# A change to a kernel

A Trainium2 kernel in raw Bass. Each change is traced through the code before it is run; then its result is given, and at the end why.

## The inputs

From the reference program:

~~~python
D_MODEL = 1024
BATCH = 1
SEQ = 512
DEPTH = 1
DEC_BATCH = 1
DEC_SEQ = 1024
PAST_LEN = 128
H_RET = 8
DK_RET = 64
DV_RET = 64
RET_CHUNK = 128
H_MLA = 4
MLA_Q_RANK = 256
MLA_KV_RANK = 128
MLA_NOPE = 128
MLA_ROPE = 64
MLA_V = 128
Q_BLOCK = 128
ROPE_BASE = 10000.0
D_MIX = H_RET * DV_RET + H_MLA * MLA_V
D_IN = 2 * H_RET * DK_RET + 2 * H_RET * DV_RET + MLA_Q_RANK + MLA_KV_RANK + MLA_ROPE
N_GROUPS = 4
EXPERTS_PER_GROUP = 8
N_EXPERTS = N_GROUPS * EXPERTS_PER_GROUP
TOP_K = 2
D_EXPERT = 512
MOE_BLOCK = 128
EPS = 1e-6
kernel_name = 'hymba_retnet_mla_hmoe_encoder'
_drawn_inputs = setup_inputs
def setup_inputs(seed: int = 0) -> dict:
    key = jax.random.key(seed)
    ks = jax.random.split(key, 20)
    f32 = jnp.float32
    nrm = lambda k, shape, scale: jax.random.normal(k, shape, f32) * scale
    base_decay = -(5.0 + jnp.arange(H_RET, dtype=f32)) * math.log(2.0)
    return {
        'x_prompt': nrm(ks[0], (BATCH, SEQ, D_MODEL), 1.0),
        'x_sample': nrm(ks[1], (DEC_BATCH, DEC_SEQ, D_MODEL), 1.0),
        'g_mix': 1.0 + nrm(ks[2], (DEPTH, D_MODEL), 0.01),
        'w_in': nrm(ks[3], (DEPTH, D_MODEL, D_IN), D_MODEL ** -0.5),
        'ret_log_decay': base_decay[None, None, :] + nrm(ks[4], (DEPTH, 2, H_RET), 0.1),
        'ret_gn_g': 1.0 + nrm(ks[5], (DEPTH, H_RET * DV_RET), 0.01),
        'mla_q_norm_g': 1.0 + nrm(ks[6], (DEPTH, MLA_Q_RANK), 0.01),
        'w_q_up': nrm(ks[7], (DEPTH, MLA_Q_RANK, H_MLA * (MLA_NOPE + MLA_ROPE)), MLA_Q_RANK ** -0.5),
        'mla_kv_norm_g': 1.0 + nrm(ks[8], (DEPTH, MLA_KV_RANK), 0.01),
        'w_kv_up': nrm(ks[9], (DEPTH, MLA_KV_RANK, H_MLA * (MLA_NOPE + MLA_V)), MLA_KV_RANK ** -0.5),
        'w_out': nrm(ks[10], (DEPTH, D_MIX, D_MODEL), D_MIX ** -0.5),
        'g_ffn': 1.0 + nrm(ks[11], (DEPTH, D_MODEL), 0.01),
        'w_router_group': nrm(ks[12], (DEPTH, D_MODEL, N_GROUPS), D_MODEL ** -0.5),
        'w_router_expert': nrm(ks[13], (DEPTH, D_MODEL, N_EXPERTS), D_MODEL ** -0.5),
        'w_exp_gate': nrm(ks[14], (DEPTH, N_EXPERTS, D_MODEL, D_EXPERT), D_MODEL ** -0.5),
        'w_exp_up': nrm(ks[15], (DEPTH, N_EXPERTS, D_MODEL, D_EXPERT), D_MODEL ** -0.5),
        'w_exp_down': nrm(ks[16], (DEPTH, N_EXPERTS, D_EXPERT, D_MODEL), D_EXPERT ** -0.5),
        'g_final': 1.0 + nrm(ks[17], (D_MODEL,), 0.01),
    }
def setup_inputs(seed=0):
    import zlib
    import numpy as np
    out = dict(_drawn_inputs(seed))
    spreads = {}
    factors = {'g_mix': 3.03,
     'ret_gn_g': 5.763,
     'mla_q_norm_g': 8.0,
     'mla_kv_norm_g': 7.256,
     'g_ffn': 3.097,
     'g_final': 5.744}
    for name, (base, spread) in spreads.items():
        noise = np.random.default_rng([zlib.crc32(name.encode()), seed]).standard_normal(out[name].shape)
        drawn = base * np.exp(spread * noise) if base else spread * noise
        out[name] = __import__('jax').numpy.asarray(drawn.astype(out[name].dtype))
    for name, factor in factors.items():
        out[name] = (out[name] * factor).astype(out[name].dtype)
    return out
~~~

## The kernel

This version passes the check below. Parts that the changes do not touch are left out, as marked.

~~~python
from contextlib import ExitStack
import numpy as np
import concourse.bass as bass
from concourse import mybir
F32 = mybir.dt.float32
F32R = mybir.dt.float32r
BF16 = mybir.dt.bfloat16
I32 = mybir.dt.int32
U32 = mybir.dt.uint32
ALU = mybir.AluOpType
ACT = mybir.ActivationFunctionType
AX = mybir.AxisListType
P = 128
D = 1024
KD = D // P
SEQS = ((0, 4), (4, 8))
TILES = 12
TOK = TILES * P
HR, DR = 8, 64
RW = HR * DR
HM, NOPE, ROPE, VD = 4, 128, 64, 128
QRANK, KVRANK = 256, 128
CW = QRANK + KVRANK + ROPE
# ... lines 24 to 27 left out
W_QN, W_KT, W_VT, W_QR, W_CAT = 0, 1024, 1536, 2048, 2560
class Steps:
    def __init__(self, eng, sem, per):
        self.eng, self.sem, self.per, self.base, self.n = eng, sem, per, 0, 0
# ... lines 32 to 44 left out
    for half in (0, 1):
        body(0, half, False)
    with eng.Fori(1, tiles // 2 - 1) as r:
        for half in (0, 1):
            body(r, half, False)
    for half in (0, 1):
        body(tiles // 2 - 1, half, half == 1)
def settle_waits(eng, tick):
    eng.sem_inc(tick, 1)
# ... lines 54 to 64 left out
def phase_sem(nc, sems, name):
    sems.append(nc.alloc_semaphore(name))
    return sems[-1]
def phase_project(nc, x_all, w_in, g_mix, g_q, g_kv, rope, ident_d, log_decay, gn_g, dist_d, index_d, span_d, mid, mixT, w_cat, absorb, shared):
    with ExitStack() as ctx:
        def sb(name, shape, dt=F32):
            return ctx.enter_context(nc.sbuf_tensor("a_" + name, shape, dt))
        sems = phase_sems(nc, ctx)
        def sem(name):
            return phase_sem(nc, sems, "a_" + name)
        N = TILES
        NST = 6
        HW = DR // 2
        w_hi = shared[:, 0:3 * KD * 512].rearrange("p (s k n) -> p s k n", s=3, k=KD)
        w_lo_rest = sb("w_lo", [P, 2, KD, 512], F32R)
        w_lo = [shared[:, 3 * KD * 512:4 * KD * 512].rearrange("p (k n) -> p k n", k=KD), w_lo_rest[:, 0], w_lo_rest[:, 1]]
        x_sb = sb("x_sb", [P, 2, D])
        xT_hi, xT_lo = sb("xT_hi", [P, 2, D], F32R), sb("xT_lo", [P, 2, D], F32R)
        late = sb("late", [P, NST, 512])
# ... lines 84 to 95 left out
        ident = sb("ident", [P, P])
        g_col, eps = sb("g_col", [P, KD]), sb("eps", [P, 1])
        index, rate, wk = sb("index", [P, 4]), sb("rate", [P, 2, HR]), sb("wk", [P, 2, HR])
        rate2, dec = sb("rate2", [P, HR]), sb("dec", [P, HR])
        ssq, root, rstd = sb("ssq", [P, N]), sb("root", [P, N]), sb("rstd", [P, N])
# ... lines 101 to 106 left out
        gate = [late[:, i] for i in range(2)]
# ... lines 108 to 110 left out
        junk = early[:, 0:512].bitcast(BF16)
# ... lines 112 to 125 left out
        s_const, s_tabs, s_eps, s_absorb = sem("const"), sem("tabs"), sem("eps"), sem("absorb")
        s_raw, s_raw2 = ([sem(f"{n}{i}") for i in range(NST)] for n in ("raw", "raw2_"))
        s_whi, s_wlo = sem("whi"), sem("wlo")
        s_x = [sem("x0"), sem("x1")]
        s_xt, s_hi, s_lo = sem("xt"), sem("hi"), sem("lo")
        s_sq, s_root, s_rstd = sem("sq"), sem("root"), sem("rstd")
        s_pv, s_vev, s_vm, s_vc = sem("pv"), sem("vev"), sem("vm"), sem("vc")
        s_pk, s_turn, s_krot, s_kw, s_kt, s_ktev = (sem(n) for n in ("pk", "turn", "krot", "kw", "kt", "ktev"))
        s_own, s_ownev, s_scan, s_zero = sem("own"), sem("ownev"), sem("scan"), sem("zero")
# ... lines 135 to 149 left out
        for first, tiles in SEQS:
# ... lines 151 to 243 left out
            def keep(t):
                pool.wait_ge(s_rtev, t + 1)
                pool.dma_start(mixT[t][:, 0:RW], retT).then_inc(s_rst, 16)
# ... lines 247 to 428 left out
            def square(t):
                act.wait_ge(s_x[t % 2], 16 * (t // 2 + 1))
                one = slice(t, t + 1)
                if t:
                    act.wait_ge(s_root, t)
                nc.scalar.activation(junk, x_sb[:, t % 2, :], ACT.Square, accum_out=ssq[:, one]).then_inc(s_sq, 1)
                act.wait_ge(s_sq, t + 1)
                nc.scalar.activation(root[:, one], ssq[:, one], ACT.Sqrt, bias=eps[:, 0:1],
                                     scale=1.0 / D).then_inc(s_root, 1)
# ... lines 438 to 796 left out
    first = table[k][c] * 512
    return shared[:, first:first + 512]
def phase_latent(nc, mid, w_cat, w_out, rope, ident_d, mixT, absorb, shared):
    SCALE = float(NOPE + ROPE) ** -0.5
    with ExitStack() as ctx:
        def sb(name, shape, dt=F32):
            return ctx.enter_context(nc.sbuf_tensor("c_" + name, shape, dt))
        sems = phase_sems(nc, ctx)
        def sem(name):
            return phase_sem(nc, sems, "c_" + name)
        ident = sb("ident", [P, P])
        angles = sb("angles", [P, TILES, 2, DR])
        work, late = sb("work", [P, 4096]), sb("late", [P, 3, 512])
        w_hi, w_lo = shared[:, 0:W_CAT], shared[:, W_CAT:2 * W_CAT]
# ... lines 811 to 836 left out
        s_whi, s_wlo, s_ohi, s_olo = sem("whi"), sem("wlo"), sem("ohi"), sem("olo")
# ... lines 838 to 873 left out
        def _(sp):
# ... lines 875 to 886 left out
            def keep_out(g):
                _, h, b = groups[g]
# ... lines 889 to 923 left out
        def _(pool):
            for t in range(TILES):
                pool.wait_ge(s_chi, t + 1)
                cols = slice(t * P, (t + 1) * P)
# ... lines 928 to 935 left out
        def _(pe):
# ... lines 937 to 950 left out
            def queries(g):
                _, h, b = groups[g]
# ... lines 953 to 958 left out
                cols = slice(b * 512, (b + 1) * 512)
# ... lines 960 to 964 left out
            def rotary(n):
# ... lines 966 to 975 left out
                for j in range(2):
                    for k in range(2):
                        cols = slice((2 * n + j) * P, (2 * n + j + 1) * P)
# ... lines 979 to 999 left out
            def fold(h, c):
# ... lines 1001 to 1007 left out
                rows = slice(W_VT + h * P, W_VT + (h + 1) * P)
                cols = slice(c * 512, (c + 1) * 512)
                three_passes(pe, pz[:], w_hi[:, rows], w_lo[:, rows], w_hi[:, cols], w_lo[:, cols],
                             True, True).then_inc(s_f, 1)
            def scores(u):
                s, h, b, j = units[u]
                g = u // 4
                first, tiles = SEQS[s]
# ... lines 1016 to 1041 left out
            def weigh(g, part):
                s, h, b = groups[g]
                first, tiles = SEQS[s]
# ... lines 1045 to 1112 left out
        def _(act):
            def split_tile(t):
                act.wait_ge(s_ct[t % 3], 16 * (t // 3 + 1))
                cols = slice(t * P, (t + 1) * P)
# ... lines 1117 to 1119 left out
            def take_m(c):
                act.wait_ge(s_m, c + 1)
                nc.scalar.activation(m_hi[:, c * 512:(c + 1) * 512], pt[:, c * 512:(c + 1) * 512], ACT.Copy,
                                     scale=SCALE).then_inc(s_mhi, 1)
# ... lines 1124 to 1162 left out
            def expo(u):
# ... lines 1164 to 1169 left out
                one = slice(u % 2, u % 2 + 1)
                nc.scalar.activation(p_sb[u % 2][:, 0:S], ps[u % 2][:, 0:S], ACT.Exp, bias=nmax[:, one],
                                     accum_out=total[:, one]).then_inc(s_exp, 1)
# ... lines 1173 to 1261 left out
        def _(dve):
            def take_m(c):
                cols = slice(c * 512, (c + 1) * 512)
# ... lines 1265 to 1318 left out
            def normalize(u):
                S = SEQS[units[u][0]][1] * P
                one = slice(u % 2, u % 2 + 1)
# ... lines 1322 to 1366 left out
            dve.wait_ge(s_whi, 1)
            nc.vector.tensor_tensor(w_lo[:, 0:W_VT], absorb[:], w_hi[:, 0:W_VT].bitcast(F32),
                                    ALU.subtract).then_inc(s_wlo, 1)
            dve.wait_ge(s_whi, 2)
            nc.vector.tensor_tensor(w_lo[:, W_VT:W_QR], w_raw[:, 0:512], w_hi[:, W_VT:W_QR].bitcast(F32),
                                    ALU.subtract)
            nc.vector.scalar_tensor_tensor(out=w_lo[:, W_QR:W_CAT], in0=w_raw[:, 512:1024], scalar=SCALE,
                                           in1=w_hi[:, W_QR:W_CAT].bitcast(F32), op0=ALU.mult,
                                           op1=ALU.subtract).then_inc(s_wlo, 1)
# ... lines 1376 to 1396 left out
NE, NG, EPG = 32, 4, 8
FE = 512
ROWS = TILES * P
MORE = 2 * ROWS // (P + 1)
# ... lines 1401 to 1403 left out
NOWHERE = 1 << 20
def raw_span(j):
    return slice(2048 * (j % 2), 2048 * (j % 2 + 1))
KB = 1024
SHARED_WORDS, SPLIT_WORDS, PLAIN_WORDS = 16384, 11264, 25536
class Map:
# ... lines 1410 to 1424 left out
    def add(self, shape, dt=F32):
# ... lines 1426 to 1431 left out
class Experts:
    def __init__(self, shared, split, plain, sem):
        halves = Map(split, 32 * KB)
        self.w_hi = [shared[:, m * 4096:(m + 1) * 4096] for m in range(3)]
        self.w_lo = [shared[:, 12288:16384], split[:, 0:4096], split[:, 4096:8192]]
        self.xT_hi, self.xT_lo = halves.add([P, D], F32R), halves.add([P, D], F32R)
        self.hT_hi, self.hT_lo = halves.add([P, FE], F32R), halves.add([P, FE], F32R)
        place = Map(plain, 84 * KB)
        self.raw = place.at([P, 3, 4096], F32, 0)
        self.y_sb = [place.at([P, D], F32, (48 + 4 * i) * KB) for i in range(2)]
        self.xg = [place.at([P, D], F32, (56 + 4 * i) * KB) for i in range(2)]
        self.act_g, self.h_sb = place.at([P, FE], F32, 80 * KB), place.at([P, FE], F32, 82 * KB)
        sb = place.add
        self.ident = sb([P, P])
        self.g_row, self.eps = sb([P, D]), sb([P, 1])
        self.lists = sb([P, NE, 2], I32)
# ... lines 1448 to 1454 stand in the diff
        self.s_raw = [sem(f"raw{j}") for j in range(6)]
# ... lines 1456 to 1471 stand in the diff
    with ExitStack() as ctx:
        def sem(name):
            return phase_sem(nc, sems, "d_" + name)
        halves, place = Map(split, 0), Map(plain, ex.end)
        sb = place.add
        blocks, n_pairs, raw = ex.blocks, ex.n_pairs, ex.raw
        mT_hi, mT_lo = halves.at([P, 2, D], F32R, 0), halves.at([P, 2, D], F32R, 8 * KB)
        x2, h_sb = place.at([P, 2, D], F32, 48 * KB), place.at([P, 2, D], F32, 56 * KB)
        mx, xr = place.at([P, 2, D], F32, 64 * KB), place.at([P, 2, D], F32, 72 * KB)
        hT = place.at([P, D], F32, 80 * KB)
        empty = place.at([P, NE * ROWS // P * 2], I32, 56 * KB)
        upto = place.at([P, MORE + AHEAD, NE], F32, 64 * KB)
        uses = place.at([P, MORE + AHEAD, NE], F32, 68 * KB)
        ident, g_row = ex.ident, ex.g_row
# ... lines 1486 to 1491 stand in the diff
        ssq, root, rstd = sb([P, 1]), sb([P, 1]), sb([P, 1])
        g8, g8max, e8 = sb([P, 8]), sb([P, 8]), sb([P, 8])
        g8i, e8i = sb([P, 8], U32), sb([P, 8], U32)
        gf, ef = sb([P, 1]), sb([P, 2])
        mask, pen, lem = sb([P, NE]), sb([P, NE]), sb([P, NE])
        hot = sb([P, 3, NE])
        seen = sb([P, NE])
        prod = sb([P, NE])
# ... lines 1500 to 1505 left out
        many_i, many, incl = sb([P, NE], I32), sb([P, NE]), sb([P, NE])
# ... lines 1507 to 1513 left out
        s_mhi, s_mlo, s_po, s_x2, s_sq, s_root, s_rstd, s_h = (
            sem(n) for n in ("mhi", "mlo", "po", "x2", "sq", "root", "rstd", "h"))
        s_ht, s_htev, s_r, s_rev, s_hot, s_pp, s_spot = (sem(n) for n in ("ht", "htev", "r", "rev", "hot", "pp", "spot"))
# ... lines 1517 to 1521 left out
        def _(sp):
            sp.dma_start(mx[:, 0, :], mixT[0]).then_inc(s_in[0], 16)
            sp.dma_start(xr[:, 0, :], x_all[0]).then_inc(s_xr[0], 16)
            sp.dma_start(ident[:], ident_d).then_inc(s_const, 16)
            sp.dma_start(route[:], route_d).then_inc(s_const, 16)
            sp.dma_start(g_row[:], g_ffn.partition_broadcast(P)).then_inc(s_const, 16)
# ... lines 1528 to 1531 left out
            def tile(r, half, last):
# ... lines 1533 to 1543 left out
                if isinstance(r, int) and t in (1, TILES - 2):
                    for j in range(3) if t == 1 else range(3, 6):
                        sp.dma_start(raw[:, j // 2, raw_span(j)],
                                     w_exp[j // 2][0][:, raw_span(j)]).then_inc(ex.s_raw[j], 16)
            pairs(sp, TILES, tile)
        @block.gpsimd
        def _(pool):
            nc.gpsimd.memset(eps[:], EPS).then_inc(s_init, 1)
            spare = empty[:].rearrange("p (m n a) -> p m n a", n=P, a=2)
# ... lines 1553 to 1563 left out
            def tile(r, half, last):
                t = 2 * r + half
                pool.wait_ge(s_x2, t + 1)
                settle_waits(pool, s_tick)
                pool.dma_start(x_mid[t], x2[:, half, :]).then_inc(s_keep[half], 16)
                pool.wait_ge(s_h, t + 1)
                settle_waits(pool, s_tick)
                pool.dma_start(h_rows[t], h_sb[:, half, :]).then_inc(s_keep[half], 16)
                if not (isinstance(t, int) and t == 0):
                    enter(t - 1, 1 - half)
            def enter(t, half):
                pool.wait_ge(s_spot, t + 1)
                settle_waits(pool, s_tick)
                for c in range(2):
                    pool.indirect_dma_start(out=table, out_offset=bass.IndirectOffsetOnAxis(
                        ap=spot_i[:, half, c:c + 1], axis=0), in_=entry[:, half, c, :],
                        in_offset=None).then_inc(s_tab[half], 16)
            pairs(pool, TILES, tile)
            enter(TILES - 1, 1)
            for half in range(2):
                pool.wait_ge(s_keep[half], 16 * TILES)
                pool.wait_ge(s_tab[half], 16 * TILES + 16 * half)
        @block.tensor
        def _(pe):
            def project(t, half):
                pe.wait_ge(s_mlo, t + 1)
                pe.wait_ge(s_x2, t - 1 if not isinstance(t, int) else max(0, t - 1))
                for b in range(2):
                    for k in range(KD):
                        rows = slice(k * P, (k + 1) * P)
# ... lines 1594 to 1599 left out
            def place_in_queue(t):
                pe.wait_ge(s_hot, t + 1)
                pe.matmul(pp[:, 0:NE], before, hot[:, 2, :], start=True, stop=False)
                pe.matmul(pp[:, 0:NE], ones, seen[:], start=False, stop=True).then_inc(s_pp, 1)
# ... lines 1604 to 1629 left out
        def _(act):
            def split(t, r, half):
                act.wait_ge(s_in[half], 16 * (r + 1))
                act.wait_ge(s_po, t - 1 if not isinstance(t, int) else max(0, t - 1))
                nc.scalar.copy(mT_hi[:, half, :], mx[:, half, :]).then_inc(s_mhi, 1)
# ... lines 1635 to 1642 left out
            def tile(r, half, last):
# ... lines 1644 to 1650 left out
                nc.scalar.activation(root[:], ssq[:], ACT.Sqrt, bias=eps[:], scale=1.0 / D).then_inc(s_root, 1)
# ... lines 1652 to 1658 left out
            act.wait_ge(s_po, TILES)
# ... lines 1660 to 1662 left out
        def _(dve):
            def split(t, half):
                dve.wait_ge(s_mhi, t + 1)
                nc.vector.tensor_tensor(mT_lo[:, half, :], mx[:, half, :], mT_hi[:, half, :].bitcast(F32),
                                        ALU.subtract).then_inc(s_mlo, 1)
# ... lines 1668 to 1702 left out
            def tile(r, half, last):
# ... lines 1704 to 1708 left out
                nc.vector.tensor_tensor(x2[:, half, :], po[half], xr[:, half, :], ALU.add).then_inc(s_x2, 1)
                dve.wait_ge(s_root, t + 1)
                nc.vector.reciprocal(rstd[:], root[:]).then_inc(s_rstd, 1)
                dve.wait_ge(s_rstd, t + 1)
                nc.vector.scalar_tensor_tensor(out=h_sb[:, half, :], in0=x2[:, half, :], scalar=rstd[:, 0:1],
                                               in1=g_row[:], op0=ALU.mult, op1=ALU.mult).then_inc(s_h, 1)
# ... lines 1715 to 1720 left out
                settle_waits(dve, s_tock)
                steps.chain(nc.vector.max(g8max[:], g8[:]))
                settle_waits(dve, s_tock)
# ... lines 1724 to 1731 left out
                settle_waits(dve, s_tock)
                steps.chain(nc.vector.max(e8[:], lem[:]))
                settle_waits(dve, s_tock)
# ... lines 1735 to 1739 left out
                nc.vector.tensor_tensor(hot[:, 2, :], hot[:, 0, :], hot[:, 1, :], ALU.add).then_inc(s_hot, 1)
# ... lines 1741 to 1745 left out
            dve.wait_ge(s_spot, TILES)
# ... lines 1747 to 1749 left out
        def count_blocks(dve):
# ... lines 1751 to 1758 left out
                                               step_no[:].unsqueeze(2).broadcast_to(shape), ALU.is_le))
            nc.vector.tensor_reduce(who[:], upto[:], AX.X, ALU.add)
            tail.chain(nc.vector.tensor_tensor(uses[:], upto[:], many[:].unsqueeze(1).broadcast_to(shape), ALU.mult))
            nc.vector.tensor_reduce(gone[:], uses[:], AX.X, ALU.add)
            tail.chain(nc.vector.tensor_scalar(who[:], who[:], float(NE - 1), None, ALU.min))
            tail.chain(nc.vector.tensor_tensor(base[:], step_no[:], gone[:], ALU.subtract))
            tail.chain(nc.vector.tensor_scalar(base[:], base[:], 1.0, float(P), ALU.add, ALU.mult))
            nc.vector.tensor_copy(blocks[:, 0, NE:], who[0:1, :])
            nc.vector.tensor_scalar(blocks[:, 1, NE:], base[0:1, :], float(ROWS - P), None, ALU.min)
# ... lines 1768 to 1774 stand in the diff
    with ExitStack() as ctx:
        def sem(name):
            return phase_sem(nc, sems, "e_" + name)
        ident, w_hi, w_lo, raw = ex.ident, ex.w_hi, ex.w_lo, ex.raw
        lists, late, code, xg, y_sb, gate = ex.lists, ex.late, ex.code, ex.xg, ex.y_sb, ex.gate
        xT_hi, xT_lo, act_g, h_sb = ex.xT_hi, ex.xT_lo, ex.act_g, ex.h_sb
        hT_hi, hT_lo, g_row, eps = ex.hT_hi, ex.hT_lo, ex.g_row, ex.eps
        ssq, root, rstd = ex.ssq, ex.root, ex.rstd
        blocks, n_pairs = ex.blocks, ex.n_pairs
        x_sum = [raw[:, t // 4, (t % 4) * D:(t % 4 + 1) * D] for t in range(TILES)]
        junk = act_g[:].bitcast(BF16)
        py, px = acc[:, 0:1024], acc[:, 2048:3072]
        pg, pu, ph = acc[:, 1024:1536], acc[:, 1536:2048], acc[:, 3072:3584]
        s_const = sem("const")
        s_raw, s_whi, s_wlo = ex.s_raw, ex.s_whi, ex.s_wlo
        s_xt, s_xhi, s_xlo = sem("xt"), sem("xhi"), sem("xlo")
        s_lists, s_copied, s_coded = sem("lists"), sem("copied"), sem("coded")
        s_late, s_xg, s_store = ([sem(f"{n}{i}") for i in range(2)] for n in ("late", "xg", "store"))
        s_gate, s_up, s_y = ex.s_gate, ex.s_up, ex.s_y
        s_silu, s_h, s_ht, s_hhi, s_hlo = (sem(n) for n in ("silu", "h", "ht", "hhi", "hlo"))
        s_ya, s_yd = sem("ya"), sem("yd")
# ... lines 1796 to 1811 stand in the diff
            sp.dma_start(g_row[:], g_final.partition_broadcast(P)).then_inc(s_const, 16)
            def load(n, e, pieces):
                for j in pieces:
                    sp.wait_ge(s_wlo[j], n)
                    sp.dma_start(raw[:, j // 2, span(j)], w_exp[j // 2][e][:, span(j)]).then_inc(s_raw[j], 16)
# ... lines 1817 to 1823 stand in the diff
                        load(n, n, range(4))
# ... lines 1825 to 1843 stand in the diff
            by_place = table.rearrange("(r x) a -> r (x a)", x=NE)
            def gather_rows(half, index):
                pool.indirect_dma_start(out=xg[half][:], out_offset=None, in_=h_rows,
                                        in_offset=bass.IndirectOffsetOnAxis(ap=index, axis=0),
                                        bounds_check=ROWS - 1, oob_is_err=False).then_inc(s_xg[half], 16)
            def add_rows(n, half, index):
                pool.wait_ge(s_ya, n + 1)
                pool.wait_ge(s_yd, n + 1)
                settle_waits(pool, s_tick)
                pool.indirect_dma_start(out=x_rows, out_offset=bass.IndirectOffsetOnAxis(ap=index, axis=0),
                                        in_=y_sb[half][:], in_offset=None, bounds_check=ROWS - 1,
                                        oob_is_err=False, compute_op=ALU.add).then_inc(s_store[half], 16)
            def list_late(half, n):
                row = pool.value_load(blocks[0:1, 1, bass.ds(n, 1)], min_val=0, max_val=ROWS - P)
                e = pool.value_load(blocks[0:1, 0, bass.ds(n, 1)], min_val=0, max_val=NE - 1)
                pool.dma_start(late[half][:], by_place[bass.ds(row, P), bass.ds(2 * e, 2)]).then_inc(s_late[half], 16)
            pool.dma_start(lists.rearrange("p e a -> p (e a)"), by_place[0:P, :]).then_inc(s_lists, 16)
            pool.wait_ge(s_lists, 16)
# ... lines 1862 to 1899 stand in the diff
                    pool.wait_ge(s_xt, 2 * n + 2)
# ... lines 1901 to 1909 stand in the diff
                for j in range(4):
                    k = 4 * b + j
                    ins = pe.transpose(px[:, k * P:(k + 1) * P], xg[half][:, k:D:KD], ident[:])
                ins.then_inc(s_xt, 1)
            def take_in(m, acc, n):
                for k in range(KD):
                    if k % 4 == 0:
                        pe.wait_ge(s_wlo[2 * m + k // 4], n + 1)
                    rows, cols = slice(k * P, (k + 1) * P), slice(k * FE, (k + 1) * FE)
# ... lines 1919 to 1929 stand in the diff
                    for b in range(2):
                        rows, cols = slice(k * P, (k + 1) * P), slice(k * D + b * 512, k * D + (b + 1) * 512)
                        ins = three_passes(pe, py[:, b * 512:(b + 1) * 512], hT_hi[:, rows], hT_lo[:, rows],
                                           w_hi[2][:, cols], w_lo[2][:, cols], k == 0, k == KF - 1)
                return ins
            def turn_hidden(n):
                pe.wait_ge(s_h, n + 1)
                pe.wait_ge(s_hlo, n)
                for k in range(KF):
                    ins = pe.transpose(ph[:, k * P:(k + 1) * P], h_sb[:, k:FE:KF], ident[:])
                ins.then_inc(s_ht, 1)
# ... lines 1941 to 1968 stand in the diff
                    nc.scalar.copy(xT_hi[:, b * 512:(b + 1) * 512], px[:, b * 512:(b + 1) * 512]).then_inc(s_xhi, 1)
            def take_y(n, r, half):
                act.wait_ge(s_y, n + 1)
                act.wait_ge(s_copied, n + 1)
# ... lines 1973 to 1986 stand in the diff
                    split(0, n)
                rows_hi(n)
                if again:
                    split(1, n)
                    split(2, n)
                    split(3, n)
                if isinstance(r, int):
                    if n:
                        late(0, True)
                else:
                    take_y(n - 2, r - 1, half)
# ... lines 1998 to 2021 stand in the diff
                    dve.wait_ge(s_xhi, 2 * n + b + 1)
                    nc.vector.tensor_tensor(xT_lo[:, cols], px[:, cols], xT_hi[:, cols].bitcast(F32),
                                            ALU.subtract).then_inc(s_xlo, 1)
            def take_y(n, r, half):
                dve.wait_ge(s_y, n + 1)
                dve.wait_ge(s_copied, n + 1)
                dve.wait_ge(s_store[half], 16 * r)
                nc.vector.tensor_scalar(y_sb[half][:, 512:1024], py[:, 512:1024], gate[half][:, 0:1], None,
                                        ALU.mult).then_inc(s_yd, 1)
            nc.vector.memset(eps[:], EPS).then_inc(s_eps, 1)
            def hidden(n):
# ... lines 2033 to 2044 stand in the diff
                    split(0, n)
                    hidden(n - 1)
                rows_lo(n)
                if again:
                    split(1, n)
                    split(2, n)
                    split(3, n)
                else:
                    count_blocks(dve)
                if isinstance(r, int):
                    if n:
                        late(0)
# ... lines 2057 to 2076 stand in the diff
    ang = pos[:, None] * inv[None, :]
    cos, sin = np.cos(ang), np.sin(ang)
    rope = np.stack([np.concatenate([cos, cos], 1), np.concatenate([-sin, sin], 1)], 1)
    j, i = np.arange(P)[:, None], np.arange(P)[None, :]
    n = np.arange(P)
    return {
        "rope": rope.reshape(TILES, P, 2, DR).astype(np.float32),
        "ident": np.eye(P, dtype=np.float32),
        "dist": np.stack([np.maximum(i - j, 0), np.maximum(j - i, 0)], 1).astype(np.float32),
# ... lines 2086 to 2103 left out
def build(nc, d, out):
# ... lines 2105 to 2111 left out
    with ExitStack() as ctx:
        s_tick, s_tock = (ctx.enter_context(nc.semaphore(n)) for n in ("tick", "tock"))
        shared = ctx.enter_context(nc.sbuf_tensor("shared", [P, SHARED_WORDS], F32R))
        with nc.sbuf_tensor("absorb", [P, W_VT], F32) as absorb:
# ... lines 2116 to 2118 left out
        w_exp = [d[n].rearrange("e (p k) n -> e p (k n)", p=P) for n in ("w_gate", "w_up", "w_down")]
        sems = phase_sems(nc, ctx)
        split = ctx.enter_context(nc.sbuf_tensor("split", [P, SPLIT_WORDS], F32R))
        plain = ctx.enter_context(nc.sbuf_tensor("plain", [P, PLAIN_WORDS], F32))
        ex = Experts(shared, split, plain, lambda name: phase_sem(nc, sems, "e_" + name))
        acc = ctx.enter_context(nc.psum_tensor("acc", [P, 4096], F32))
        block = ctx.enter_context(nc.Block())
        s_normed, count_blocks = phase_mix(
            nc, block, sems, shared, split, plain, acc, ex, mixT, d["x"], d["g_ffn"], d["w_rg"], d["w_re"], d["ident"],
            d["route"], d["blocks"], x_mid, h_rows.rearrange("(t p) n -> t p n", p=P), table, s_tick, s_tock, w_exp)
        phase_experts(nc, block, sems, split, plain, acc, ex, w_exp, h_rows, table, s_tick, x_mid, d["g_final"], out,
# ... lines 2130 to 2147 left out
~~~

## The check

Each version is built for the chip and then run in the instruction-level simulator with its race detector on. The run must end, and the outputs must be finite and agree with the reference within bounds. A version can fail by a data race, a semaphore race, a deadlock, NaN or inf, wrong values, a read of memory that it has not written, or a refusal by the build. The simulator fills memory that was never written with NaN and refuses most reads of bytes that still belong to an earlier tile.

## Change 1, to the kernel above

~~~diff
--- before.py
+++ after.py
@@ -1448,7 +1448,8 @@
         self.late = [sb([P, 2], I32) for _ in range(2)]
         self.code = [sb([P, 1], I32) for _ in range(2)]
         self.gate = [sb([P, 1]) for _ in range(2)]
-        self.ssq, self.root, self.rstd = sb([P, TILES]), sb([P, TILES]), sb([P, TILES])
+        self.ssq, self.root, self.rstd = (sb([P, TILES + 3]) for _ in range(3))
+        self.spare = sb([P, 1], I32)
         self.blocks = sb([1, 2, NBLK], I32)
         self.n_pairs = sb([1, 2], I32)
         self.end = place.next
@@ -1456,16 +1457,21 @@
         self.s_whi = [sem(f"whi{j}") for j in range(6)]
         self.s_wlo = [sem(f"wlo{j}") for j in range(6)]
         self.s_gate, self.s_up, self.s_y = sem("gate"), sem("up"), sem("y")
-        self.s_pairs = sem("pairs")
-    def upper(self, eng, j, n):
-        eng.wait_ge(self.s_raw[j], 16 * (n + 1))
+        self.s_pairs, self.s_moved = sem("pairs"), [sem("moved0"), sem("moved1")]
+    def source(self, j, moved):
+        return self.raw[:, 0 if moved else j // 2, raw_span(j)]
+    def upper(self, eng, j, n, moved=False):
+        if moved:
+            eng.wait_ge(self.s_moved[j - 4], 16)
+        else:
+            eng.wait_ge(self.s_raw[j], 16 * (n + 1))
         eng.wait_ge((self.s_gate, self.s_up, self.s_y)[j // 2], n)
         cols = raw_span(j)
-        eng.copy(self.w_hi[j // 2][:, cols], self.raw[:, j // 2, cols]).then_inc(self.s_whi[j], 1)
-    def lower(self, eng, j, n):
+        eng.copy(self.w_hi[j // 2][:, cols], self.source(j, moved)).then_inc(self.s_whi[j], 1)
+    def lower(self, eng, j, n, moved=False):
         eng.wait_ge(self.s_whi[j], n + 1)
         cols = raw_span(j)
-        eng.tensor_tensor(self.w_lo[j // 2][:, cols], self.raw[:, j // 2, cols],
+        eng.tensor_tensor(self.w_lo[j // 2][:, cols], self.source(j, moved),
                           self.w_hi[j // 2][:, cols].bitcast(F32), ALU.subtract).then_inc(self.s_wlo[j], 1)
 def phase_mix(nc, block, sems, shared, split, plain, acc, ex, mixT, x_all, g_ffn, w_rg, w_re, ident_d, route_d, blocks_d, x_mid,
               h_rows, table, s_tick, s_tock, w_exp):
@@ -1486,6 +1492,7 @@
         route = sb([P, 2 * NE + 2 * P])
         e_id, e_grp = route[:, 0:NE], route[:, NE:2 * NE]
         before, ones = route[:, 2 * NE:2 * NE + P], route[:, 2 * NE + P:]
+        ex.ones = ones
         w_r, g_col = sb([P, KD, NG + NE]), sb([P, KD])
         eps = sb([P, 1])
         junk = sb([P, D], BF16)
@@ -1768,7 +1775,7 @@
             tail.chain(nc.vector.tensor_scalar(many_i[:, 0:1], incl[:, NE - 1:NE], float(NE + 1), None, ALU.add))
             tail.chain(nc.vector.tensor_scalar(many_i[:, 0:1], many_i[:, 0:1], 1, None, ALU.logical_shift_right))
             nc.vector.tensor_copy(n_pairs[:, 0:1], many_i[0:1, 0:1])
-            nc.vector.tensor_scalar(n_pairs[:, 1:2], many_i[0:1, 0:1], -1.0, None, ALU.add).then_inc(ex.s_pairs, 1)
+            nc.vector.tensor_scalar(n_pairs[:, 1:2], many_i[0:1, 0:1], float(-NE // 2), None, ALU.add).then_inc(ex.s_pairs, 1)
         return s_h, count_blocks
 def phase_experts(nc, block, sems, split, plain, acc, ex, w_exp, h_rows, table, s_tick, x_mid, g_final, out, s_normed, count_blocks):
     KF = FE // P
@@ -1796,16 +1803,26 @@
         s_eps = sem("eps")
         s_xmid = [sem(f"xmid{j}") for j in range(6)]
         s_sq, s_root, s_rstd, s_out, s_kept = (sem(n) for n in ("sq", "root", "rstd", "out", "kept"))
+        s_diag, s_across, s_both, s_twice, s_index = (sem(n) for n in ("diag", "across", "both", "twice", "index"))
+        s_za, s_zb, s_late_out = sem("za"), sem("zb"), sem("late_out")
+        py_end, p_twice, p_across = acc[:, 1024:2048], px, acc[:, 3584:3584 + P]
+        diag, both = h_sb[:, 0:P], h_sb[:, P:2 * P]
+        id_a, id_b, hits = (h_sb[:, 2 * P + i:2 * P + i + 1] for i in range(3))
+        order = list(range(4, TILES)) + list(range(4))
         span = raw_span
-        def pair_count(eng):
-            return eng.value_load(n_pairs[0:1, 0:1], min_val=NE // 2, max_val=(NE + MORE + 1) // 2)
+        def last_pair(eng):
+            return eng.value_load(n_pairs[0:1, 1:2], min_val=0, max_val=(MORE + 1) // 2) + (NE // 2 - 1)
         def each_block(eng, body):
             for half in range(2):
-                body(0, half)
+                body(0, half, False)
             eng.wait_ge(ex.s_pairs, 1)
-            with eng.Fori(1, pair_count(eng)) as r:
+            last = last_pair(eng)
+            with eng.Fori(1, last) as r:
                 for half in range(2):
-                    body(r, half)
+                    body(r, half, False)
+            for half in range(2):
+                body(last, half, True)
+            return last
         @block.sync
         def _(sp):
             sp.wait_ge(s_normed, TILES)
@@ -1817,7 +1834,7 @@
             def expert(n):
                 return n if isinstance(n, int) else sp.value_load(blocks[0:1, 0, bass.ds(n, 1)], min_val=0,
                                                                   max_val=NE - 1)
-            def step(r, half):
+            def step(r, half, final):
                 n = 2 * r + half
                 if isinstance(r, int):
                     if n:
@@ -1825,19 +1842,34 @@
                 else:
                     load(n, expert(n), range(4))
                     load(n - 1, expert(n - 1), (4, 5))
-            each_block(sp, step)
-            last = sp.value_load(n_pairs[0:1, 1:2], min_val=0, max_val=(NE + MORE + 1) // 2)
-            load(2 * last + 1, expert(2 * last + 1), (4, 5))
-            pairs_done = pair_count(sp)
+            last = each_block(sp, step)
+            e_end = expert(2 * last + 1)
+            for j in (4, 5):
+                sp.wait_ge(s_wlo[j - 4], 2 * last + 2)
+                sp.dma_start(ex.source(j, True), w_exp[2][e_end][:, span(j)]).then_inc(ex.s_moved[j - 4], 16)
             for half in range(2):
-                sp.wait_ge(s_store[half], 16 * pairs_done)
-            for j in range(6):
+                sp.wait_ge(s_store[half], 16 * last)
+            def fetch(j):
                 sp.dma_start(raw[:, j // 2, span(j)].rearrange("p (t n) -> p t n", t=2),
                              x_mid[2 * j:2 * j + 2].rearrange("t p n -> p t n")).then_inc(s_xmid[j], 16)
-            for t in range(TILES):
-                sp.wait_ge(s_out, t + 1)
-                sp.dma_start(out[t], x_sum[t]).then_inc(s_kept, 16)
+            def keep(i):
+                sp.wait_ge(s_out, i + 1)
+                sp.dma_start(out[order[i]], x_sum[order[i]]).then_inc(s_kept, 16)
+            for j in (2, 3):
+                sp.wait_ge(s_wlo[j], 2 * last + 2)
+                fetch(j)
+            for j in (4, 5):
+                sp.wait_ge(s_wlo[j], 2 * last + 1)
+                fetch(j)
+            for i in range(3):
+                keep(i)
+            for j in (0, 1):
+                sp.wait_ge(s_wlo[4 + j], 2 * last + 2)
+                fetch(j)
+            for i in range(3, TILES):
+                keep(i)
             sp.wait_ge(s_kept, 16 * TILES)
+            sp.wait_ge(s_late_out, 32)
         @block.gpsimd
         def _(pool):
             x_rows = x_mid.rearrange("t p n -> (t p) n")
@@ -1862,38 +1894,38 @@
             settle_waits(pool, s_tick)
             for half in range(2):
                 gather_rows(half, lists[:, half, 0:1])
-            for n in range(NE - 2):
+            for n in range(NE - 4):
                 half = n % 2
                 if n >= 2:
                     pool.wait_ge(s_ya, n - 1)
                     pool.wait_ge(s_yd, n - 1)
                 nc.gpsimd.tensor_copy(gate[half], lists[:, n, 1:2].bitcast(F32)).then_inc(s_copied, 1)
+                if n + 2 >= NE - 4:
+                    nc.gpsimd.tensor_copy(late[half], lists[:, n + 2, :]).then_inc(s_coded, 1)
                 pool.wait_ge(s_xt, 2 * n + 2)
                 settle_waits(pool, s_tick)
-                if n + 2 < NE - 2:
-                    gather_rows(half, lists[:, n + 2, 0:1])
-                else:
-                    pool.wait_ge(ex.s_pairs, 1)
-                    list_late(half, n + 2)
-                    pool.wait_ge(s_late[half], 16)
-                    settle_waits(pool, s_tick)
-                    gather_rows(half, late[half][:, 0:1])
+                gather_rows(half, lists[:, n + 2, 0:1])
                 if n >= 2:
                     pool.wait_ge(s_store[half], 16 * (n // 2))
                 if n:
                     add_rows(n - 1, 1 - half, lists[:, n - 1, 0:1])
-            nc.gpsimd.tensor_copy(code[1], lists[:, NE - 3, 0:1]).then_inc(s_coded, 1)
-            pool.wait_ge(s_coded, 1)
-            with pool.Fori(NE // 2 - 1, pair_count(pool)) as r:
+            nc.gpsimd.tensor_copy(code[1], lists[:, NE - 5, 0:1]).then_inc(s_coded, 1)
+            pool.wait_ge(s_coded, 3)
+            pool.wait_ge(ex.s_pairs, 1)
+            def take_list(r, half):
+                n = 2 * r + half
+                pool.wait_ge(s_store[half], 16 * r)
+                pool.wait_ge(s_ya, n - 1)
+                pool.wait_ge(s_yd, n - 1)
+                settle_waits(pool, s_tick)
+                nc.gpsimd.tensor_copy(code[half], late[half][:, 0:1])
+                nc.gpsimd.tensor_copy(gate[half], late[half][:, 1:2].bitcast(F32)).then_inc(s_copied, 1)
+                pool.wait_ge(s_copied, n + 1)
+            last = last_pair(pool)
+            with pool.Fori(NE // 2 - 2, last) as r:
                 for half in range(2):
                     n = 2 * r + half
-                    pool.wait_ge(s_store[half], 16 * r)
-                    pool.wait_ge(s_ya, n - 1)
-                    pool.wait_ge(s_yd, n - 1)
-                    settle_waits(pool, s_tick)
-                    nc.gpsimd.tensor_copy(code[half], late[half][:, 0:1])
-                    nc.gpsimd.tensor_copy(gate[half], late[half][:, 1:2].bitcast(F32)).then_inc(s_copied, 1)
-                    pool.wait_ge(s_copied, n + 1)
+                    take_list(r, half)
                     pool.wait_ge(s_xg[half], 16 * (r + 1))
                     list_late(half, n + 2)
                     pool.wait_ge(s_late[half], 16 * (r - NE // 2 + 3))
@@ -1901,9 +1933,28 @@
                     settle_waits(pool, s_tick)
                     gather_rows(half, late[half][:, 0:1])
                     add_rows(n - 1, 1 - half, code[1 - half])
-            last = pool.value_load(n_pairs[0:1, 1:2], min_val=0, max_val=(NE + MORE + 1) // 2)
-            pool.wait_ge(s_store[0], 16 * last + 16)
-            add_rows(2 * last + 1, 1, code[1])
+            take_list(last, 0)
+            add_rows(2 * last - 1, 1, code[1])
+            take_list(last, 1)
+            pool.wait_ge(s_xt, 4 * last + 4)
+            settle_waits(pool, s_tick)
+            for half in range(2):
+                pool.indirect_dma_start(out=xg[half][:], out_offset=None, in_=x_rows,
+                                        in_offset=bass.IndirectOffsetOnAxis(ap=code[half], axis=0),
+                                        bounds_check=ROWS - 1, oob_is_err=False).then_inc(s_xg[half], 16)
+            pool.wait_ge(s_xg[0], 16 * (last + 2))
+            pool.wait_ge(s_ya, 2 * last + 1)
+            pool.wait_ge(s_yd, 2 * last + 1)
+            nc.gpsimd.tensor_tensor(xg[0][:], xg[0][:], y_sb[0][:], ALU.add).then_inc(s_za, 1)
+            out_rows = out.rearrange("t p n -> (t p) n")
+            pool.wait_ge(s_kept, 16 * TILES)
+            pool.wait_ge(s_index, 3)
+            for half in range(2):
+                pool.wait_ge(s_out, TILES + half + 1)
+                settle_waits(pool, s_tick)
+                pool.indirect_dma_start(out=out_rows, out_offset=bass.IndirectOffsetOnAxis(
+                    ap=code[1] if half else ex.spare[:], axis=0), in_=xg[half][:], in_offset=None,
+                    bounds_check=ROWS - 1, oob_is_err=False).then_inc(s_late_out, 16)
         @block.tensor
         def _(pe):
             def transpose_rows(b, half):
@@ -1919,11 +1970,12 @@
                     ins = three_passes(pe, acc[:], xT_hi[:, rows], xT_lo[:, rows], w_hi[m][:, cols],
                                        w_lo[m][:, cols], k == 0, k == KD - 1)
                 return ins
-            def give_out(n, ks):
+            def give_out(n, ks, py=py, own=False):
                 if 0 in ks:
                     pe.wait_ge(s_hlo, n + 1)
-                    pe.wait_ge(s_ya, n)
-                    pe.wait_ge(s_yd, n)
+                    if not own:
+                        pe.wait_ge(s_ya, n)
+                        pe.wait_ge(s_yd, n)
                 for k in ks:
                     if k % 2 == 0:
                         pe.wait_ge(s_wlo[4 + k // 2], n + 1)
@@ -1941,28 +1993,37 @@
             pe.wait_ge(s_xg[0], 16)
             transpose_rows(0, 0)
             transpose_rows(1, 0)
-            def step(r, half):
+            def step(r, half, final):
                 n = 2 * r + half
                 pe.wait_ge(s_xlo, 2 * (n + 1))
                 pe.wait_ge(s_h, n)
                 take_in(0, pg, n).then_inc(s_gate, 1)
                 take_in(1, pu, n).then_inc(s_up, 1)
-                pe.wait_ge(s_xg[1 - half], 16 * (r + half + 1))
-                transpose_rows(0, 1 - half)
-                transpose_rows(1, 1 - half)
+                if not (final and half):
+                    pe.wait_ge(s_xg[1 - half], 16 * (r + half + 1))
+                    transpose_rows(0, 1 - half)
+                    transpose_rows(1, 1 - half)
                 if isinstance(r, int) and n == 0:
                     turn_hidden(0)
                 else:
                     give_out(n - 1, (0, 1, 2))
                     turn_hidden(n)
                     give_out(n - 1, (3,)).then_inc(s_y, 1)
-            each_block(pe, step)
-            last = pe.value_load(n_pairs[0:1, 1:2], min_val=0, max_val=(NE + MORE + 1) // 2)
-            give_out(2 * last + 1, range(KF)).then_inc(s_y, 1)
+            last = each_block(pe, step)
+            pe.wait_ge(s_diag, 1)
+            pe.matmul(p_across, ex.ones, diag, start=True, stop=True).then_inc(s_across, 1)
+            give_out(2 * last + 1, range(KF), py_end, True).then_inc(s_y, 1)
+            pe.wait_ge(s_both, 1)
+            pe.wait_ge(s_ya, 2 * last + 1)
+            pe.wait_ge(s_yd, 2 * last + 1)
+            for b in range(2):
+                cols = slice(b * 512, (b + 1) * 512)
+                ins = pe.matmul(p_twice[:, cols], both, y_sb[0][:, cols], start=True, stop=True)
+            ins.then_inc(s_twice, 1)
         @block.scalar
         def _(act):
-            def split(j, n):
-                ex.upper(nc.scalar, j, n)
+            def split(j, n, moved=False):
+                ex.upper(nc.scalar, j, n, moved)
             def rows_hi(n):
                 for b in range(2):
                     act.wait_ge(s_xt, 2 * n + b + 1)
@@ -1973,14 +2034,14 @@
                 act.wait_ge(s_store[half], 16 * r)
                 nc.scalar.activation(y_sb[half][:, 0:512], py[:, 0:512], ACT.Copy,
                                      scale=gate[half][:, 0:1]).then_inc(s_ya, 1)
-            def late(n, first):
-                split(4, n)
-                split(5, n)
+            def late(n, first, moved=False):
+                split(4, n, moved)
+                split(5, n, moved)
                 act.wait_ge(s_ht, n + 1)
                 if not first:
                     act.wait_ge(s_y, n)
                 nc.scalar.copy(hT_hi[:], ph[:]).then_inc(s_hhi, 1)
-            def step(r, half):
+            def step(r, half, final):
                 n = 2 * r + half
                 again = not (isinstance(r, int) and n == 0)
                 if again:
@@ -1998,24 +2059,29 @@
                     late(n - 1, False)
                 act.wait_ge(s_gate, n + 1)
                 nc.scalar.activation(act_g[:], pg[:], ACT.Silu).then_inc(s_silu, 1)
-            each_block(act, step)
-            last = act.value_load(n_pairs[0:1, 1:2], min_val=0, max_val=(NE + MORE + 1) // 2)
+            last = each_block(act, step)
+            act.wait_ge(s_eps, 1)
+            nc.scalar.activation(root[:, TILES + 2:], eps[:], ACT.Sqrt, bias=eps[:])
             take_y(2 * last, last, 0)
-            late(2 * last + 1, False)
-            take_y(2 * last + 1, last, 1)
-            act.wait_ge(s_eps, 1)
-            for t in range(TILES):
-                act.wait_ge(s_xmid[t // 2], 16)
-                act.wait_ge(s_rstd, t)
-                one = slice(t, t + 1)
-                nc.scalar.activation(junk, x_sum[t], ACT.Square, accum_out=ssq[:, one]).then_inc(s_sq, 1)
-                act.wait_ge(s_sq, t + 1)
+            late(2 * last + 1, False, True)
+            def square(i, rows):
+                one = slice(i, i + 1)
+                nc.scalar.activation(junk, rows, ACT.Square, accum_out=ssq[:, one]).then_inc(s_sq, 1)
+                act.wait_ge(s_sq, i + 1)
                 nc.scalar.activation(root[:, one], ssq[:, one], ACT.Sqrt, bias=eps[:],
                                      scale=1.0 / D).then_inc(s_root, 1)
+            act.wait_ge(s_h, 2 * last + 2)
+            for i, t in enumerate(order):
+                act.wait_ge(s_xmid[t // 2], 16)
+                square(i, x_sum[t])
+            act.wait_ge(s_za, 1)
+            square(TILES, xg[0][:])
+            act.wait_ge(s_zb, 2)
+            square(TILES + 1, xg[1][:])
         @block.vector
         def _(dve):
-            def split(j, n):
-                ex.lower(nc.vector, j, n)
+            def split(j, n, moved=False):
+                ex.lower(nc.vector, j, n, moved)
             def rows_lo(n):
                 for b in range(2):
                     cols = slice(b * 512, (b + 1) * 512)
@@ -2033,12 +2099,12 @@
                 dve.wait_ge(s_silu, n + 1)
                 dve.wait_ge(s_up, n + 1)
                 nc.vector.tensor_tensor(h_sb[:], act_g[:], pu[:], ALU.mult).then_inc(s_h, 1)
-            def late(n):
+            def late(n, moved=False):
                 dve.wait_ge(s_hhi, n + 1)
                 nc.vector.tensor_tensor(hT_lo[:], ph[:], hT_hi[:].bitcast(F32), ALU.subtract).then_inc(s_hlo, 1)
-                split(4, n)
-                split(5, n)
-            def step(r, half):
+                split(4, n, moved)
+                split(5, n, moved)
+            def step(r, half, final):
                 n = 2 * r + half
                 again = not (isinstance(r, int) and n == 0)
                 if again:
@@ -2057,20 +2123,43 @@
                 else:
                     take_y(n - 2, r - 1, half)
                     late(n - 1)
-            each_block(dve, step)
-            last = dve.value_load(n_pairs[0:1, 1:2], min_val=0, max_val=(NE + MORE + 1) // 2)
+            last = each_block(dve, step)
             hidden(2 * last + 1)
             take_y(2 * last, last, 0)
-            late(2 * last + 1)
-            take_y(2 * last + 1, last, 1)
+            dve.wait_ge(s_copied, 2 * last + 2)
+            dve.wait_ge(s_ht, 2 * last + 2)
+            nc.vector.tensor_copy(id_a, code[0])
+            nc.vector.tensor_copy(id_b, code[1]).then_inc(s_index, 1)
+            dve.wait_ge(s_index, 1)
+            nc.vector.tensor_scalar(diag, ident[:], id_b, None, ALU.mult).then_inc(s_diag, 1)
+            late(2 * last + 1, True)
+            dve.wait_ge(s_across, 1)
+            nc.vector.tensor_scalar(both, p_across, id_a, None, ALU.is_equal).then_inc(s_both, 1)
+            dve.wait_ge(s_both, 1)
+            nc.vector.tensor_reduce(hits, both, AX.X, ALU.add).then_inc(s_index, 1)
+            dve.wait_ge(s_index, 2)
+            nc.vector.scalar_tensor_tensor(out=ex.spare[:], in0=hits, scalar=float(NOWHERE), in1=id_a, op0=ALU.mult,
+                                           op1=ALU.add).then_inc(s_index, 1)
             dve.wait_ge(s_const, 16)
-            for t in range(TILES):
-                one = slice(t, t + 1)
-                dve.wait_ge(s_root, t + 1)
+            def scale(i, rows):
+                one = slice(i, i + 1)
+                dve.wait_ge(s_root, i + 1)
                 nc.vector.reciprocal(rstd[:, one], root[:, one]).then_inc(s_rstd, 1)
-                dve.wait_ge(s_rstd, t + 1)
-                nc.vector.scalar_tensor_tensor(out=x_sum[t], in0=x_sum[t], scalar=rstd[:, one], in1=g_row[:],
+                dve.wait_ge(s_rstd, i + 1)
+                nc.vector.scalar_tensor_tensor(out=rows, in0=rows, scalar=rstd[:, one], in1=g_row[:],
                                                op0=ALU.mult, op1=ALU.mult).then_inc(s_out, 1)
+            for i, t in enumerate(order):
+                if i == TILES - 2:
+                    dve.wait_ge(s_twice, 1)
+                    dve.wait_ge(s_xg[1], 16 * (last + 2))
+                    nc.vector.tensor_tensor(xg[1][:], xg[1][:], p_twice, ALU.add).then_inc(s_zb, 1)
+                    dve.wait_ge(s_zb, 1)
+                    dve.wait_ge(s_y, 2 * last + 2)
+                    nc.vector.scalar_tensor_tensor(out=xg[1][:], in0=py_end, scalar=gate[1][:, 0:1], in1=xg[1][:],
+                                                   op0=ALU.mult, op1=ALU.add).then_inc(s_zb, 1)
+                scale(i, x_sum[t])
+            for half in range(2):
+                scale(TILES + half, xg[half][:])
 def tables():
     inv = np.float32(1) / (10000.0 ** (np.arange(0, DR, 2) / DR)).astype(np.float32)
     pos = np.concatenate([np.arange(n * P, dtype=np.float32) for _, n in SEQS])
~~~

### Trace

1. Hunks in order.
- Experts: `ssq, root, rstd` grow to 15 columns and `spare` is new.
- `s_moved`; `source`, `upper` and `lower` gain `moved`.
- Mix: `ex.ones`; `n_pairs[1]` becomes count minus 16.
- Experts setup: new semaphores, `py_end` (banks 2 and 3), `p_twice` (banks 4 and 5), `p_across` (bank 7), pieces of `h_sb`, `order`, and `each_block` with a peeled last pair.
- SP: moved loads, reordered fetches and keeps.
- Pool: static loop of 28, `take_list`, tail gathers and scatters.
- PE: last `give_out` goes to `py_end`, plus two matmuls.
- ACT: `square`, and an early Sqrt.
- DVE: identity test, `scale`, and combination of the last blocks.

2. Pair count. `float(-NE // 2)` is -16, and `last_pair` adds 15, so `last` = pairs - 1. With no extra blocks, (0+33)>>1 = 16, giving a stored 0 and `last` = 15. MORE = 3072//129 = 23, so the largest stored value is 12, `last` is 27 and the highest block is 55. The old loop listed blocks up to 57, so `blocks` is indexed less far than before. `Fori(1, last)` excludes its end, as `pairs` also relies on; the peeled body covers `last`.

3. Pool static loop, n = 0..27. Gathers reach list 29. At n=26 `late[0]` takes list 28, at n=27 `late[1]` takes list 29, and `code[1]` takes list 27. `s_coded` reaches 3, matching `wait_ge(s_coded, 3)`. Does the int32 copy spoil gate bits? Conversion through fp32 would round a number near 2^30 to a multiple of 64, at most 32 ulp of the gate, about 4e-6 relative. Row indices are exact. Harmless either way.

4. Dynamic loop from r=14, n=28. `s_store[0] >= 224`: even blocks 0..26 make 14 adds. `s_xg[0] >= 240`: even gathers 0..28 make 15. `list_late(0, 30)` and `s_late[0] >= 16*(14-16+3)` = 16, the first such load. `add_rows(27, 1, code[1])` matches list 27. Half 1: odd adds 1..27 make 14, before `code[1]` is overwritten. At r=last-1 the lists loaded are 2last and 2last+1, exactly the final pair.

5. Pool tail. `take_list(last,0)` needs `last` even adds, the last being block 2last-2, issued in the loop. `add_rows(2last-1, 1, code[1])` precedes `take_list(last,1)`, which waits for that add. Thus every accumulate has landed before x_mid is gathered. `s_xt >= 4last+4`: one initial pair of increments, then one for each step except the final half, giving 2(2last+2). So `xg` is free of PE readers. Each `s_xg` then reaches 16(last+2).

6. Are adds to x_mid still serial? `add_rows(2last-1)` follows `s_store[0] >= 16*last`, so block 2last-2 has landed. Serial, as accumulating DMAs require.

7. SP weights. Moved pieces 4 and 5 go to `raw[:, 0]`, after `s_wlo[0]` and `s_wlo[1]` reach 2last+2; a lower follows its upper through `s_whi`, so both readers are done. Peeled steps load `(4,5)` for 2last-1 and 2last; only 2last+1 remains, and that is the moved one. `upper` waits `s_y >= 2last+1`, so `w_hi[2]` is free.

8. SP fetches. Tiles 4..7 use `raw[:,1]` after `s_wlo[2]`, `s_wlo[3]` = 2last+2. Tiles 8..11 use `raw[:,2]` after `s_wlo[4]`, `s_wlo[5]` = 2last+1, with no later load there. Tiles 0..3 overwrite the moved weights after `s_wlo[4]`, `s_wlo[5]` = 2last+2. `order` starts with 4, so `keep(0..2)` can finish before tiles 0..3 are fetched. Both `s_store` totals precede every fetch.

9. PE tail. `py_end` covers the gate and up banks. The Silu read is ahead of `s_h`, the product read is `s_h` itself, and `turn_hidden` waited for it. With `own=True` the waits on `s_ya` and `s_yd` vanish, but bank pair 0/1 is not written. `p_twice` overwrites `px`: the final step waited `s_xlo >= 4last+4`, which follows `s_xhi`. `p_across` in bank 7 overlaps none of the expert views; mix readers there lie in omitted lines, earlier in these queues.

10. Deadlock around `s_diag`? DVE needs `s_ht >= 2last+2`. PE reaches it after `hidden(2last+1)`, which DVE issues first, and after `late(2last)`. `take_y(2last)` needs `s_y = 2last+1`, which follows that same `turn_hidden`. DVE then raises `s_diag`, PE issues across, and `late(2last+1)` feeds `give_out`. Pool's `s_copied = 2last+2` needs only `s_ya`, `s_yd` = 2last. No cycle.

11. Scratch in `h_sb`. Columns 0..258 are written after `s_ht`, when PE has read all of `h_sb`. `id_a` and `id_b` are int32 to fp32 copies, exact to 2^20. `ex.ones` lies above `ex.end`, outside all expert buffers, loaded in mix.

12. Algebra. `ones.T @ diag` puts id_b[n] on every row; `both[a,b]` is equality; `both.T @ y_A` adds A's contribution to matching B rows. A hit moves A's destination by NOWHERE, out of bounds. Padding pairs may match, but only feed rows that are dropped. Their `xg` bytes are old rows in a region mix had filled, hence written; the padding gate's value is in omitted lines, though its product was already formed before.

13. Combination. A is gathered x plus `y_sb[0]` after `s_za` ordering; no later `take_y` writes `y_sb[0]`. B adds `p_twice`, waits `s_zb`, then adds gate[1] * `py_end` after `s_y = 2last+2`. Each instruction reads one PSUM tensor. GpSimd touches only SBUF.

14. Norm. Columns 0..13 are separate, so dropping the `s_rstd` wait on ACT reuses nothing. `junk` aliases `act_g`, closed by `act.wait_ge(s_h, 2 * last + 2)`. Column 14 is the early Sqrt, of positive input, unread.

15. Output. Scatters wait `s_kept = 192`, `s_index = 3`, and `s_out` 13 and 14. The two scatters are mutually unordered: could they meet? Their valid rows are made disjoint by `ex.spare`, and each block holds unique tokens. The table scatters in `enter` likewise run two at once to distinct rows. SP ends after `s_late_out = 32`.

16. Space: ten more words before padding in `plain`; the total cannot be formed from printed lines.

17. Forecast: pass. The riskiest access is the final gather of x_mid, closed by `pool.wait_ge(s_store[half], 16 * r)` in both `take_list(last, ...)` calls. Residual doubt rests on the unordered final scatters and the tight `plain` map.

Verdict before the run: it passes the check (chance of passing: 82 in 100).

### Result

The version passed the check. It also gave the right result on a Trainium2 chip.

## Why change 1 passed

A near version failed with a semaphore race:

~~~text
SemaphoreRace: Activation (I-11356) waits for semaphore $106 e_raw4 >= 496, which can be met by SP (I-9765) (incremented it to 496) and also by SP (I-9788) (incremented it to 512): on hardware the wait may pass after either.
~~~

From that version to this one:

~~~diff
--- before.py
+++ after.py
@@ -1458,9 +1458,12 @@
         self.s_wlo = [sem(f"wlo{j}") for j in range(6)]
         self.s_gate, self.s_up, self.s_y = sem("gate"), sem("up"), sem("y")
-        self.s_pairs = sem("pairs")
+        self.s_pairs, self.s_moved = sem("pairs"), [sem("moved0"), sem("moved1")]
     def source(self, j, moved):
         return self.raw[:, 0 if moved else j // 2, raw_span(j)]
     def upper(self, eng, j, n, moved=False):
-        eng.wait_ge(self.s_raw[j], 16 * (n + 1))
+        if moved:
+            eng.wait_ge(self.s_moved[j - 4], 16)
+        else:
+            eng.wait_ge(self.s_raw[j], 16 * (n + 1))
         eng.wait_ge((self.s_gate, self.s_up, self.s_y)[j // 2], n)
         cols = raw_span(j)
@@ -1773,5 +1776,5 @@
             tail.chain(nc.vector.tensor_scalar(many_i[:, 0:1], many_i[:, 0:1], 1, None, ALU.logical_shift_right))
             nc.vector.tensor_copy(n_pairs[:, 0:1], many_i[0:1, 0:1])
-            nc.vector.tensor_scalar(n_pairs[:, 1:2], many_i[0:1, 0:1], -1.0, None, ALU.add).then_inc(ex.s_pairs, 1)
+            nc.vector.tensor_scalar(n_pairs[:, 1:2], many_i[0:1, 0:1], float(-NE // 2), None, ALU.add).then_inc(ex.s_pairs, 1)
         return s_h, count_blocks
 def phase_experts(nc, block, sems, split, plain, acc, ex, w_exp, h_rows, table, s_tick, x_mid, g_final, out, s_normed, count_blocks):
@@ -1809,5 +1812,5 @@
         span = raw_span
         def last_pair(eng):
-            return eng.value_load(n_pairs[0:1, 1:2], min_val=NE // 2 - 1, max_val=(NE + MORE + 1) // 2 - 1)
+            return eng.value_load(n_pairs[0:1, 1:2], min_val=0, max_val=(MORE + 1) // 2) + (NE // 2 - 1)
         def each_block(eng, body):
             for half in range(2):
@@ -1844,5 +1847,5 @@
             for j in (4, 5):
                 sp.wait_ge(s_wlo[j - 4], 2 * last + 2)
-                sp.dma_start(ex.source(j, True), w_exp[2][e_end][:, span(j)]).then_inc(s_raw[j], 16)
+                sp.dma_start(ex.source(j, True), w_exp[2][e_end][:, span(j)]).then_inc(ex.s_moved[j - 4], 16)
             for half in range(2):
                 sp.wait_ge(s_store[half], 16 * last)
~~~

The easiest place to break is the last down-weight load. SP issues it into `raw[:, 0]` once `s_wlo[0]` and `s_wlo[1]` reach `2 * last + 2`. An ordinary `load` first waits `s_wlo[j] >= n`, so the previous load of piece j has been consumed before the semaphore rises again. The moved load has no wait on `s_wlo[4]`. DVE issues `split(0, 2 * last + 1)` before `late(2 * last)`, and ACT has the same order, so ACT may still be waiting for block `2 * last` when the moved load starts.

The near version raised `s_raw[4]` there. With `last` = 15, the load for block 30 brings it to 496 and the moved load to 512; the message names exactly these two against ACT's wait for 496. The DMA page of the Trainium skill gives the chip's side: engines finish independently, so a later load's early increments can fill the count while block 30's weights are partly stale. The buffers differ, so only the count was unsafe.

`.then_inc(ex.s_moved[j - 4], 16)` and `eng.wait_ge(self.s_moved[j - 4], 16)` keep it right: each of the two semaphores is raised once and waited for at its full count. The rule, separate semaphores for loads in flight together when a wait counts only the earlier one, comes from the message and that page. This version passed the simulator and the chip; the near version on a chip: not run.

The trace in hindsight. The forecast was right. Step 7 came nearest: it checked the moved load's buffer, readers and `w_hi[2]`, but never asked which semaphore it raises or whether `s_wlo[4]` orders it after block 2last's load. The real risk was therefore passed over.

Step 10 is false in "needs only `s_ya`, `s_yd` = 2last": `take_list(last, 1)` also waits `s_store[1] >= 16 * last`. That is met by `add_rows(2last-1)`, so there is still no cycle.

The passes settle the doubts over the two final scatters and the space of `plain`. Step 9 on mix readers of bank 7, step 12 on the padding gate and step 16 on space rested on left-out lines.

To carry over. When a DMA load is moved to another buffer and its wait for the old buffer's release is dropped, check whether that wait also kept two increments of one semaphore apart; if so, and a wait counts only the earlier one, the load needs a separate semaphore, or something else, such as another wait, that orders its increment after the earlier increment or after the wait that counts it.
